# A change to a kernel

A Trainium2 kernel in raw Bass. Each change is traced through the code before it is run; then its result is given, and at the end why.

## The inputs

From the reference program:

~~~python
D_MODEL = 1024
BATCH = 1
SEQ = 2048
DEPTH = 1
DEC_BATCH = 1
DEC_SEQ = 64
PAST_LEN = 1024
CHUNK = 64
N_HEADS = 8
N_KV_HEADS = 2
HEAD_DIM = 64
Q_GROUP = N_HEADS // N_KV_HEADS
ATTN_WIDTH = N_HEADS * HEAD_DIM
KV_WIDTH = N_KV_HEADS * HEAD_DIM
WINDOW = 128
WINDOW_CHUNKS = WINDOW // CHUNK
CONV_CH = D_MODEL // 2
CONV_K = 31
MIX_WIDTH = ATTN_WIDTH + CONV_CH
IN_WIDTH = ATTN_WIDTH + 2 * KV_WIDTH + 2 * CONV_CH
N_BUCKETS = 32
MAX_DISTANCE = 128
N_GROUPS = 4
EXPERTS_PER_GROUP = 4
N_EXPERTS = N_GROUPS * EXPERTS_PER_GROUP
TOP_K = 2
D_EXPERT = D_MODEL // 4
ALPHA = (2 * DEPTH) ** 0.25
BETA = (8 * DEPTH) ** -0.25
LN_EPS = 1e-5
NEG_INF = -1e30
kernel_name = "hybrid_swa_conformer_hmoe_stream_step"
~~~

The reference program's inputs, by name, type and shape:

~~~text
x_prompt: float32 [1, 2048, 1024]
x_sample: float32 [1, 64, 1024]
cache_attn_k: float32 [1, 1, 128, 2, 64]
cache_attn_v: float32 [1, 1, 128, 2, 64]
state_conv: float32 [1, 1, 30, 512]
c_prompt: float32 [1, 1024]
c_sample: float32 [1, 1024]
rel_bias: float32 [32, 8]
w_ada: float32 [1, 1024, 6144]
b_ada: float32 [1, 6144]
w_in: float32 [1, 1024, 1792]
attn_sinks: float32 [1, 8]
w_dw: float32 [1, 31, 512]
b_dw: float32 [1, 512]
conv_ln_g: float32 [1, 512]
conv_ln_b: float32 [1, 512]
w_out: float32 [1, 1024, 1024]
ln1_g: float32 [1, 1024]
ln1_b: float32 [1, 1024]
w_group: float32 [1, 1024, 4]
b_group: float32 [1, 4]
w_erouter: float32 [1, 1024, 4, 4]
b_erouter: float32 [1, 4, 4]
w_gate: float32 [1, 16, 1024, 256]
w_up: float32 [1, 16, 1024, 256]
w_down: float32 [1, 16, 256, 1024]
ln2_g: float32 [1, 1024]
ln2_b: float32 [1, 1024]
~~~

## The kernel

This version passes the check below. Parts that the changes do not touch are left out, as marked.

~~~python
import math
from contextlib import ExitStack
import numpy as np
import concourse.bass as bass
from concourse import mybir
F32 = mybir.dt.float32
F16 = mybir.dt.float16
I32 = mybir.dt.int32
ALU = mybir.AluOpType
ACT = mybir.ActivationFunctionType
AX = mybir.AxisListType
P = 128
D = 1024
KD = D // P
SEQ = 2048
SMP = 64
HEADS = 8
KV = 2
GROUP = HEADS // KV
HD = 64
AW = HEADS * HD
KVW = KV * HD
CH = 512
CB = CH // P
TAPS = 31
HIST = TAPS - 1
# ... lines 27 to 31 left out
NG = 4
EPG = 4
NE = NG * EPG
DE = 256
KE = DE // P
NR = NG + NE
# ... lines 38 to 41 left out
W_SCALE = 64.0
# ... lines 43 to 46 left out
WEIGHT_RING = 4
# ... lines 48 to 61 left out
def count(per_tile, j, n=0):
    m, c = j
    return m * (2 * per_tile) + (c * per_tile + n)
def over_steps(eng, body, first=0, tiles=TILES):
    last = tiles // 2 * 2
# ... lines 67 to 73 left out
def is_tile(j, n):
    return isinstance(j[0], int) and j[1] == n
# ... lines 76 to 88 left out
def build(nc, a):
# ... lines 90 to 94 left out
    with ExitStack() as keep:
        def kept(name, shape, dt=F32):
            return keep.enter_context(nc.sbuf_tensor(name, shape, dt))
        K = {
            "ident": kept("ident", [P, P]),
            "mhalf": kept("mhalf", [P, 1]),
            "waited": keep.enter_context(nc.semaphore("waited")),
# ... lines 102 to 109 left out
        with ExitStack() as mixer:
            def held(name, shape, dt=F32):
                return mixer.enter_context(nc.sbuf_tensor(name, shape, dt))
            M = {
# ... lines 114 to 129 left out
        F = {
            "rows": kept("final_rows", [P, 4, D]),
            "x1": kept("x1", [P, 2, D]),
            "rows_loaded": keep.enter_context(nc.semaphore("final_rows_loaded")),
            "x1_loaded": [keep.enter_context(nc.semaphore(f"x1_loaded{n}")) for n in range(2)],
        }
        with ExitStack() as ring:
            def held(name, shape, dt=F32):
                return ring.enter_context(nc.sbuf_tensor(name, shape, dt))
            W = {
                "gate_up": held("w_gate_up_ring", [P, WEIGHT_RING, KD, 2, DE]),
                "down": held("w_down_ring", [P, WEIGHT_RING, KE, D]),
                "loaded": [ring.enter_context(nc.semaphore(f"w_loaded{n}")) for n in range(WEIGHT_RING)],
# ... lines 143 to 148 left out
ADA_COLS = 6 * D // ADA_CHUNKS
ADA_RING = 3
RAW_RING = 3
SPLITS_PER_CHUNK = 2
def setup(nc, a, K, M, vec_rows, bias_rows):
    with ExitStack() as ctx:
        def sb(name, shape, dt=F32):
            return ctx.enter_context(nc.sbuf_tensor(name, shape, dt))
# ... lines 157 to 177 left out
        ps_t = ctx.enter_context(nc.psum_tensor("ps_setup_t", [P, 4, P], F32))
        ps_u = ctx.enter_context(nc.psum_tensor("ps_setup_u", [P, 4, P], F32))
        ps_b = ctx.enter_context(nc.psum_tensor("ps_setup_b", [P, 512], F32))
        ps_mod = [ctx.enter_context(nc.psum_tensor(f"ps_mod{n}", [2, ADA_COLS], F32)) for n in range(2)]
        ps_ada = ctx.enter_context(nc.psum_tensor("ps_ada", [P, 48, 2], F32))
# ... lines 183 to 219 left out
        with nc.Block() as block:
# ... lines 221 to 252 left out
            def _(act):
# ... lines 254 to 264 left out
                def load_piece(i):
                    src, _, cols = pieces[i]
# ... lines 267 to 302 left out
            def _(pe):
# ... lines 304 to 306 left out
                def turn_small():
                    pe.wait_ge(small_loaded, 16 * 9)
                    pe.transpose(ps_u[:, 0, :], cache_k[:], K["ident"][:]).then_inc(history_turned, 1)
                    for c in range(CB):
                        mm = pe.transpose(ps_b[:, c * HIST:(c + 1) * HIST], conv_rows[:, c * P:(c + 1) * P], K["ident"][0:HIST, 0:HIST])
                    mm.then_inc(history_turned, 1)
                    pe.wait_ge(cols_ready, 1)
                    for c in range(CB):
                        mm = pe.transpose(ps_t[:, c, 0:TAPS], dw_rows[:, c * P:(c + 1) * P], K["ident"][0:TAPS, 0:TAPS])
# ... lines 316 to 319 left out
                def turn_mod(c):
                    pe.wait_ge(mod_row_ready, c + 1)
                    for b in range(ADA_COLS // P):
                        mm = pe.transpose(ps_ada[:, c * (ADA_COLS // P) + b, :], mod_rows[:, c % 2, b * P:(b + 1) * P], K["ident"][0:2, 0:2])
                    mm.then_inc(mod_turned, 1)
                for c in range(ADA_CHUNKS):
# ... lines 326 to 328 left out
                    for k in range(KD):
                        mm = pe.matmul(ps_mod[c % 2][:], c_silu[:, k:16:KD], w_ada[:, c % ADA_RING, k, :], start=(k == 0), stop=(k == KD - 1))
# ... lines 331 to 339 left out
            def _(dve):
                dve.wait_ge(tanh_ready, 1)
                dve.scalar_tensor_tensor(c_silu[:], c_tanh[:], 1.0, M["cols"][:, 0:16], ALU.add, ALU.mult).then_inc(c_ready, 1)
                dve.wait_ge(c_ready, 1)
                dve.tensor_scalar(c_silu[:], c_silu[:], 0.5, None, ALU.mult).then_inc(c_ready, 1)
                dve.tensor_scalar(M["cols"][:, CLN_G:B_DW], M["cols"][:, CLN_G:B_DW], 0.5, None, ALU.mult).then_inc(sink_ready, 1)
                dve.wait_ge(small_loaded, 16 * 9)
                dve.tensor_scalar(M["nsink"][:], M["sink"][:], -1.0, None, ALU.mult).then_inc(sink_ready, 1)
                split = 0
                for c in range(ADA_CHUNKS):
                    while split < min(len(pieces), SPLITS_PER_CHUNK * (c - 2)):
                        _, (hi, lo), cols = pieces[split]
                        dve.wait_ge(hi_ready, split + 1)
                        dve.scalar_tensor_tensor(lo, raw[:, split % RAW_RING, :cols], W_SCALE, hi, ALU.mult, ALU.subtract).then_inc(lo_ready, 1)
# ... lines 354 to 359 left out
                cols = M["cols"]
                b_ada = cols[:, B_ADA:B_ADA + 48].rearrange("p (b s) -> p b s", s=1).to_broadcast([P, 48, 2])
                dve.tensor_tensor(mod[:], ps_ada[:], b_ada, ALU.add).then_inc(mod_ready, 1)
                dve.wait_ge(mod_ready, 1)
                part = lambda n: mod[:, n * KD:(n + 1) * KD, :].rearrange("p k s -> p s k")
                col = lambda c: cols[:, c:c + KD].rearrange("p (s k) -> p s k", s=1).to_broadcast([P, 2, KD])
                dve.tensor_scalar(vec[:, 0], part(1), 1.0, None, ALU.add).then_inc(vec_ready, 1)
                dve.tensor_copy(vec[:, 1], part(0)).then_inc(vec_ready, 1)
                dve.tensor_scalar(vec[:, 2], part(2), 1.0, 1.0 / (ALPHA * W_SCALE), ALU.add, ALU.mult).then_inc(vec_ready, 1)
                dve.tensor_scalar(vec[:, 5], part(5), 1.0, 1.0 / ALPHA, ALU.add, ALU.mult).then_inc(vec_ready, 1)
                dve.tensor_scalar(onesc[:], part(4), 1.0, None, ALU.add).then_inc(vec_ready, 1)
                dve.wait_ge(vec_ready, 5)
                dve.tensor_tensor(vec[:, 3], onesc[:], col(LN1_G), ALU.mult).then_inc(vec_ready, 1)
                dve.tensor_tensor(vec[:, 4], onesc[:], col(LN1_B), ALU.mult).then_inc(vec_ready, 1)
                dve.wait_ge(vec_ready, 7)
                dve.tensor_tensor(vec[:, 4], vec[:, 4], part(3), ALU.add).then_inc(vec_ready, 1)
        nc.clear_and_free_semaphores(sems)
# ... lines 377 to 383 stand in the diff
    while True:
        at -= 2
        if at < 0:
# ... lines 387 to 394 left out
def mix(nc, a, K, M, vec_rows, hidden2, normed1):
    with ExitStack() as ctx:
        def sb(name, shape, dt=F32):
            return ctx.enter_context(nc.sbuf_tensor(name, shape, dt))
        def sem(name):
            return ctx.enter_context(nc.semaphore(name))
        ident, mhalf, waited = K["ident"], K["mhalf"], K["waited"]
# ... lines 402 to 405 left out
        hT = [sb(f"hT_{part}", [P, KD, P], F16) for part in ("hi", "lo")]
        q_tok = sb("q_tok", [P, AW])
        gate = sb("gate", [P, CH])
        qT = sb("qT", [P, 2, GROUP, P])
        y = sb("y", [P, 2, CB, P])
        probs = sb("probs", [P, HEADS, 2 * P])
        pT = sb("pT", [P, 2, 2, 2, P])
        o_tok = sb("o_tok", [P, AW])
        mixT = [sb(f"mixT_{part}", [P, KD, P], F16) for part in ("hi", "lo")]
        conv = sb("conv", [P, CB, P])
        y_tok = sb("y_tok", [P, CH])
        z_tanh = y_tok[:].rearrange("p (c t) -> p c t", c=CB)
        u_out = sb("u_out", [P, CH])
        v1 = sb("v1", [P, D])
        n1 = sb("n1", [P, D])
        h2 = sb("h2", [P, D])
        h2T = sb("h2T", [P, KD, P])
# ... lines 423 to 428 left out
        rden = sb("rden", [P, HEADS])
        y_stat = sb("y_stat", [P, 6])
        y_aggr = sb("y_aggr", [P, 2])
        y_small = sb("y_small", [P, 3])
        l_stat = sb("l_stat", [P, 2, 6])
# ... lines 434 to 442 stand in the diff
        in_rows_loaded = sem("in_rows_loaded")
        gate_row_loaded = sem("gate_row_loaded")
        ln_rows_loaded = sem("ln_rows_loaded")
# ... lines 446 to 449 left out
        proj_done = sem("proj_done")
# ... lines 451 to 459 left out
        out_done = sem("out_done")
# ... lines 461 to 464 left out
        q_ready = sem("q_ready")
        kv_ready = sem("kv_ready")
        gate_ready = sem("gate_ready")
        qT_ready = sem("qT_ready")
        kT_ready = sem("kT_ready")
        uT_ready = sem("uT_ready")
# ... lines 471 to 476 left out
        z_ready = sem("z_ready")
        z_tanh_ready = sem("z_tanh_ready")
        n1_ready = sem("n1_ready")
        out_copied = sem("out_copied")
# ... lines 481 to 487 left out
        o_ready = sem("o_ready")
        u_ready = sem("u_ready")
        taps_done = sem("taps_done")
# ... lines 491 to 499 left out
        logits_saved = sem("logits_saved")
        h_ready = sem("h_ready")
        residual_added = sem("residual_added")
        y_rstd_ready = sem("y_rstd_ready")
        l_rstd_ready = sem("l_rstd_ready")
        h2_ready = sem("h2_ready")
# ... lines 506 to 512 stand in the diff
                what, number, j = was
                s, per = emptied[what]
                pe.wait_ge(s, count(per, j, per if what == "z" else number + 1))
        def turn_bank(name, n):
            return turn[[(x, y) for x, y, _ in TURNS].index((name, n)) % 2]
        TAP_OPS = TAPS * CB
        TAP_CUTS = (10, 12, 13, 15, 22, 26, 28)
        Q0, K0, V0, A0, G0 = 0, AW, AW + KVW, AW + 2 * KVW, AW + 2 * KVW + CH
        with nc.Block() as block:
            @block.sync
            def _(sp):
                def row(n, seq):
                    return vec_rows[n, seq:seq + 1, :].to_broadcast([P, D])
                def load_x(j):
# ... lines 527 to 529 left out
                    src = a["x_sample"] if n == SMP else a["x_prompt"][prompt_rows(j), :]
                    sp.dma_start(x_h[:n, p, :], src).then_inc(x_loaded[p], 16)
# ... lines 532 to 539 left out
                def step(i):
# ... lines 541 to 546 left out
                    if (j := lagged(i, 2)) is not None:
# ... lines 548 to 550 left out
                        src = a["x_sample"] if n == SMP else a["x_prompt"][prompt_rows(j), :]
# ... lines 552 to 582 left out
            def _(pool):
# ... lines 584 to 591 left out
                def step(i):
# ... lines 593 to 608 left out
                    if (j := lagged(i, 3)) is not None:
# ... lines 610 to 623 left out
                        pool.tensor_tensor(n1[:n, :], n1[:n, :], ln1_rows[:n, 0, :], ALU.mult).then_inc(x1_ready, 1)
                        pool.wait_ge(x1_ready, count(2, j, 1))
                        pool.tensor_tensor(n1[:n, :], n1[:n, :], ln1_rows[:n, 1, :], ALU.add).then_inc(x1_ready, 1)
                    if (j := lagged(i, 2)) is not None:
                        n = rows_of(j)
                        pool.wait_ge(conv_hi_ready, count(1, j, 1))
                        pool.tensor_tensor(mixT[1][:, 4:8, :n], conv[:, :, :n], mixT[0][:, 4:8, :n], ALU.subtract).then_inc(convT_ready, 1)
# ... lines 631 to 638 left out
            def _(act):
                def step(i):
                    if (j := lagged(i, 0)) is not None:
                        p, n = j[1] % 2, rows_of(j)
                        if not (is_tile(j, 0) or is_tile(j, 1)):
                            act.wait_ge(kT_ready, count(1, j))
                            act.wait_ge(scores_done, count(4, j, -4))
                            act.copy(M["kT"][:, p, 0:P], M["kT"][:, 1 - p, P:2 * P]).then_inc(carried, 1)
# ... lines 647 to 649 left out
                            act.copy(M["vprev"][:, p, :], M["kv"][:, 1 - p, KVW:2 * KVW]).then_inc(carried, 1)
                            act.wait_ge(uT_ready, count(1, j))
                            act.wait_ge(taps_done, count(TAP_OPS, j, -TAP_OPS))
                            act.copy(M["uT"][:, p, :, 0:HIST], M["uT"][:, 1 - p, :, P:P + HIST]).then_inc(carried, 1)
                    if (j := lagged(i, 3)) is not None:
                        n = rows_of(j)
                        for h in range(2):
# ... lines 657 to 663 stand in the diff
                        if not is_tile(j, 0):
                            act.wait_ge(conv_ready, count(1, j))
                        act.activation(y_tok[:n, :].rearrange("p (c q) -> p c q", c=CB), turn_bank("y", 0)[:n, :, :], ACT.Identity,
                                       scale=y_small[:n, 1:2], bias=y_small[:n, 2:3]).then_inc(y_normed, 1)
                    if (j := lagged(i, 0)) is not None:
                        p, n = j[1] % 2, rows_of(j)
                        act.wait_ge(proj_done, count(4, j, 1))
# ... lines 671 to 677 stand in the diff
                        act.wait_ge(z_turned, count(1, j, 1))
                        if not is_tile(j, 0):
                            act.wait_ge(convT_ready, count(1, j))
                        for c in range(CB):
                            act.activation(conv[:, c, :n], turn_bank("z", 0)[:, c, :n], ACT.Identity,
                                           scale=M["cols"][:, CLN_G + c:CLN_G + c + 1],
                                           bias=M["cols"][:, CLN_B + c:CLN_B + c + 1]).then_inc(z_ready, 1)
                        act.wait_ge(z_ready, count(4, j, 4))
                        act.activation(z_tanh[:, :, :n], conv[:, :, :n], ACT.Tanh).then_inc(z_tanh_ready, 1)
# ... lines 687 to 693 stand in the diff
                        if not is_tile(j, 0):
                            act.wait_ge(n1_stored, count(16, j))
                            act.wait_ge(x1_ready, count(2, j))
                        act.activation(n1[:n, :], v1[:n, :], ACT.Identity, scale=l_small[:n, 1:2], bias=l_small[:n, 2:3]).then_inc(n1_ready, 1)
                    if (j := lagged(i, 0)) is not None:
# ... lines 699 to 702 left out
                        act.copy(qT[:, p, :, :n], turn_bank("q", 0)[:, :, :n]).then_inc(qT_ready, 1)
                        act.wait_ge(k_turned, count(1, j, 1))
                        act.copy(M["kT"][:, p, P:P + n], turn_bank("k", 0)[:, 0, :n]).then_inc(kT_ready, 1)
                    if (j := lagged(i, 2)) is not None:
                        n = rows_of(j)
                        act.wait_ge(conv_ready, count(1, j, 1))
                        if not is_tile(j, 0):
                            act.wait_ge(out_done, count(2, j))
                        act.copy(mixT[0][:, 4:8, :n], conv[:, :, :n]).then_inc(conv_hi_ready, 1)
# ... lines 712 to 720 left out
                        act.wait_ge(sink_arg_ready, count(1, j, 1))
                        act.activation(sink_exp[:n, :], sink_arg[:n, :], ACT.Exp).then_inc(sink_exp_ready, 1)
                    if (j := lagged(i, 0)) is not None:
                        p, n = j[1] % 2, rows_of(j)
# ... lines 725 to 731 stand in the diff
                            act.wait_ge(h2_turned, count(2, j, h + 1))
                            if h == 0 and not is_tile(j, 0):
                                act.wait_ge(logits_done, count(1, j))
                            act.copy(h2T[:, 4 * h:4 * h + 4, :n], turn_bank("h2", h)[:, :, :n]).then_inc(h2T_ready, 1)
                    if (j := lagged(i, 1)) is not None:
                        n = rows_of(j)
                        halves = halves_of(j)
                        for f in range(4):
# ... lines 740 to 742 left out
                            w = turn_bank("p", f)
                            for kt, rows_k in halves:
                                if len(halves) == 2 and rows_k == P and n == P:
                                    continue
                                last = act.copy(pT[:rows_k, f % 2, :, kt, :n], w[:rows_k, kt:4:2, :n])
                            if len(halves) == 2 and n == P:
                                last = act.copy(pT[:, f % 2].rearrange("p h k q -> p (h k) q"), w[:, :, :])
                            last.then_inc(pT_ready, 1)
                    if (j := lagged(i, 0)) is not None:
                        p, n = j[1] % 2, rows_of(j)
                        act.wait_ge(u_turned, count(1, j, 1))
                        if not (is_tile(j, 0) or is_tile(j, 1)):
                            act.wait_ge(taps_done, count(TAP_OPS, j, -TAP_OPS))
                        act.activation(M["uT"][:, p, :, HIST:HIST + n], turn_bank("u", 0)[:, :, :n], ACT.Copy, scale=0.5 / W_SCALE).then_inc(uT_ready, 1)
                        if is_tile(i, 0) or is_tile(i, TILES - 1):
                            if is_tile(i, TILES - 1):
                                act.wait_ge(cache_stored["sample"], 16 * 4)
                            act.activation(u_out[:n, :], gate[:n, :], ACT.Copy, scale=0.5 / W_SCALE).then_inc(u_out_ready, 1)
                    if (j := lagged(i, -1)) is not None:
                        n = rows_of(j)
                        for h in range(2):
                            act.wait_ge(x_turned, count(2, j, h + 1))
                            if h == 0 and not is_tile(j, 0):
                                act.wait_ge(proj_done, count(4, j))
                            act.copy(hT[0][:, 4 * h:4 * h + 4, :n], turn_bank("x", h)[:, :, :n]).then_inc(hT_hi_ready, 1)
                    if (j := lagged(i, 1)) is not None:
                        n = rows_of(j)
                        act.wait_ge(pv_done, count(4, j, 4))
                        act.wait_ge(rden_ready, count(1, j, 1))
                        if not is_tile(j, 0):
# ... lines 773 to 779 stand in the diff
                        act.wait_ge(o_turned, count(1, j, 1))
                        if not is_tile(j, 0):
                            act.wait_ge(out_done, count(2, j))
                        act.copy(mixT[0][:, 0:4, :n], turn_bank("o", 0)[:, :, :n]).then_inc(oT_hi_ready, 1)
                over_steps(act, step, first=-1)
            @block.vector
            def _(dve):
                def taps(j, first, last):
# ... lines 788 to 794 left out
                    for k in range(first, last):
                        for c in range(CB):
                            u = M["uT"][:, p, c, k:k + n]
# ... lines 798 to 807 stand in the diff
                        j, n = j1, rows_of(j1)
                        lo, hi = (P, 2 * P) if is_tile(j, 1) else (0, P + n)
                        if r == 0 and not is_tile(j, 0):
# ... lines 811 to 814 left out
                        for s in range(2):
                            h = 2 * r + s
                            ins = dve.tensor_tensor_reduce(probs[:n, h, lo:hi], score[r % 2][:n, s, lo:hi], M["bias"][:n, h, lo:hi],
                                                           1.0, -3e38, ALU.add, ALU.max, row_max[:n, h:h + 1])
                        ins.then_inc(scores_used, 1)
                    if j1 is not None:
                        taps(j1, 0, TAP_CUTS[0])
                    if j2 is not None:
                        j, n = j2, rows_of(j2)
                        dve.wait_ge(y_turned, count(1, j, 1))
                        dve.bn_stats(y_stat[:n, :], turn_bank("y", 0)[:n].rearrange("p c q -> p (c q)")).then_inc(y_stats, 1)
# ... lines 826 to 829 left out
                        dve.tensor_scalar(y_small[:n, 0:1], y_aggr[:n, 1:2], EPS, None, ALU.add).then_inc(y_stats, 1)
                    if j1 is not None:
                        score_round(0)
                    if j2 is not None:
                        j, n = j2, rows_of(j2)
                        dve.wait_ge(y_rstd_ready, count(1, j, 1))
                        dve.scalar_tensor_tensor(y_small[:n, 2:3], y_aggr[:n, 0:1], -1.0, y_small[:n, 1:2], ALU.mult, ALU.mult).then_inc(y_shift_ready, 1)
                        dve.wait_ge(oT_hi_ready, count(1, j, 1))
                        if not is_tile(j, 0):
                            dve.wait_ge(out_done, count(2, j))
                        dve.tensor_tensor(mixT[1][:, 0:4, :n], turn_bank("o", 0)[:, :, :n], mixT[0][:, 0:4, :n], ALU.subtract).then_inc(oT_ready, 1)
# ... lines 841 to 854 left out
                    if j1 is not None:
                        taps(j1, TAP_CUTS[1], TAP_CUTS[2])
                    if j3 is not None:
                        j, n = j3, rows_of(j3)
                        dve.wait_ge(l_rstd_ready, count(1, j, 1))
                        dve.scalar_tensor_tensor(l_small[:n, 2:3], l_aggr[:n, 0:1], -1.0, l_small[:n, 1:2], ALU.mult, ALU.mult).then_inc(l_shift_ready, 1)
                    if j2 is not None:
                        j, n = j2, rows_of(j2)
                        dve.wait_ge(z_tanh_ready, count(1, j, 1))
                        dve.scalar_tensor_tensor(conv[:, :, :n], z_tanh[:, :, :n], 1.0, conv[:, :, :n], ALU.add, ALU.mult).then_inc(conv_ready, 1)
                    if j1 is not None:
                        taps(j1, TAP_CUTS[2], TAP_CUTS[3])
                    if j1 is not None:
                        j, n = j1, rows_of(j1)
# ... lines 869 to 873 left out
                        dve.scalar_tensor_tensor(nmax[:n, :], row_max[:n, :], -1.0, M["nsink"][:n, :], ALU.mult, ALU.min).then_inc(nmax_ready, 1)
                        dve.wait_ge(nmax_ready, count(1, j, 1))
                        dve.tensor_tensor(sink_arg[:n, :], M["sink"][:n, :], nmax[:n, :], ALU.add).then_inc(sink_arg_ready, 1)
                    if j1 is not None:
                        taps(j1, TAP_CUTS[3], TAP_CUTS[4])
                    if j1 is not None:
                        j, n = j1, rows_of(j1)
                        dve.wait_ge(probs_ready, count(8, j, 8))
                        dve.wait_ge(sink_exp_ready, count(1, j, 1))
                        dve.tensor_tensor(den[:n, :], prob_sum[:n, :], sink_exp[:n, :], ALU.add).then_inc(den_ready, 1)
                        dve.wait_ge(den_ready, count(1, j, 1))
                        dve.reciprocal(rden[:n, :], den[:n, :]).then_inc(rden_ready, 1)
                    if j1 is not None:
                        taps(j1, TAP_CUTS[4], TAP_CUTS[5])
                    if j0 is not None:
# ... lines 889 to 900 stand in the diff
                    if j1 is not None:
                        taps(j1, TAP_CUTS[6], TAPS)
                    if (j := lagged(i, -1)) is not None:
                        n = rows_of(j)
                        for h in range(2):
                            dve.wait_ge(hT_hi_ready, count(2, j, h + 1))
                            if h == 0 and not is_tile(j, 0):
                                dve.wait_ge(proj_done, count(4, j))
                            k = slice(4 * h, 4 * h + 4)
                            dve.tensor_tensor(hT[1][:, k, :n], turn_bank("x", h)[:, :, :n], hT[0][:, k, :n], ALU.subtract).then_inc(hT_ready, 1)
                over_steps(dve, step, first=-1)
            @block.tensor
# ... lines 913 to 933 stand in the diff
                    if r == 0:
                        pe.wait_ge(qT_ready, count(1, j, 1))
                        pe.wait_ge(kT_ready, count(1, j, 1))
# ... lines 937 to 941 left out
                    for e in range(2):
                        g = (2 * r + e) % GROUP
                        mm = pe.matmul(score[r % 2][:n, e, lo:hi], qT[s * HD:(s + 1) * HD, p, g, :n],
                                       M["kT"][s * HD:(s + 1) * HD, p, lo:hi], start=True, stop=True)
                    mm.then_inc(scores_done, 1)
                def step(i):
                    j0, j1, j2, j3 = (lagged(i, lag) for lag in range(4))
                    if j2 is not None:
                        j, n = j2, rows_of(j2)
                        pe.wait_ge(taps_done, count(TAP_OPS, j, TAP_OPS))
                        turn_in(i, "y", 0, [(c, y[:, j[1] % 2, c, :n], P, n) for c in range(CB)], y_turned)
                    if j1 is not None:
                        score_round(j1, 0)
# ... lines 955 to 967 stand in the diff
                    if j0 is not None:
                        p, n = j0[1] % 2, rows_of(j0)
                        pe.wait_ge(q_ready, count(1, j0, 1))
# ... lines 971 to 990 stand in the diff
                        halves = halves_of(j)
# ... lines 992 to 1004 stand in the diff
                            pe.wait_ge(probs_ready, count(8, j, 2 * f + 2))
                            turn_in(i, "p", f, [(2 * e + kt, probs[:n, 2 * f + e, kt * P:kt * P + nk], n, nk)
                                                for e in range(2) for kt, nk in halves], p_turned)
# ... lines 1008 to 1010 left out
                    if j0 is not None:
                        n = rows_of(j0)
                        pe.wait_ge(u_ready, count(1, j0, 1))
                        turn_in(i, "u", 0, [(c, gate[:n, c * P:(c + 1) * P], n, P) for c in range(CB)], u_turned)
# ... lines 1015 to 1017 left out
                        for h in range(2):
                            turn_in(i, "x", h, [(c, x_h[:n, p, (4 * h + c) * P:(4 * h + c + 1) * P], n, P) for c in range(4)], x_turned)
                    if j2 is not None:
                        j, n = j2, rows_of(j2)
# ... lines 1022 to 1029 stand in the diff
                        turn_in(i, "o", 0, [(c, o_tok[:n, c * P:(c + 1) * P], n, P) for c in range(4)], o_turned)
                over_steps(pe, step, first=-1)
def load_expert(sp, a, W, e, b):
    if isinstance(e, int):
# ... lines 1034 to 1037 left out
    sp.dma_start(W["gate_up"][:, b, :, 0, :], gate_v.rearrange("(p k) f -> p k f", k=KD)).then_inc(W["loaded"][b], 16)
    sp.dma_start(W["gate_up"][:, b, :, 1, :], up_v.rearrange("(p k) f -> p k f", k=KD)).then_inc(W["loaded"][b], 16)
    sp.dma_start(W["down"][:, b, :, :], down_v.rearrange("(p k) n -> p k n", k=KE)).then_inc(W["loaded"][b], 16)
def route(nc, a, K, W):
    with ExitStack() as ctx:
        def sb(name, shape, dt=F32):
            return ctx.enter_context(nc.sbuf_tensor(name, shape, dt))
        def sem(name):
            return ctx.enter_context(nc.semaphore(name))
        T = TILES
        SLOT_RING = 4
        ident = K["ident"]
# ... lines 1050 to 1059 left out
        before = sb("equal_before", [P, T, EPG])
# ... lines 1061 to 1075 left out
        place = sb("place", [P, T, NE])
# ... lines 1077 to 1102 left out
        with nc.Block() as block:
# ... lines 1104 to 1142 left out
            def _(dve):
# ... lines 1144 to 1162 left out
                done(dve.tensor_tensor(picked[:].rearrange("p t e g -> p t g e"), K["logits"][:, :, NG:NR].rearrange("p t (g e) -> p t g e", g=NG),
                                       group_hot[:].rearrange("p t (g e) -> p t g e", e=1).to_broadcast([P, T, NG, EPG]), ALU.mult))
# ... lines 1165 to 1188 left out
                src, shift = 0, 1
                while shift < T + 1:
                    done(dve.tensor_copy(running[:, 1 - src, 0:shift, :], running[:, src, 0:shift, :]))
                    done(dve.tensor_tensor(running[:, 1 - src, shift:, :], running[:, src, shift:, :], running[:, src, 0:T + 1 - shift, :], ALU.add))
                    src, shift = 1 - src, 2 * shift
# ... lines 1194 to 1230 left out
def experts(nc, a, K, W, F, vec_rows, normed1, hidden2, expert_rows):
    with ExitStack() as ctx:
        def sb(name, shape, dt=F32):
            return ctx.enter_context(nc.sbuf_tensor(name, shape, dt))
        def sem(name):
            return ctx.enter_context(nc.semaphore(name))
        ident, waited = K["ident"], K["waited"]
# ... lines 1238 to 1243 left out
        gate = sb("expert_gate", [P, DE])
# ... lines 1245 to 1248 left out
        turn = [ctx.enter_context(nc.psum_tensor(f"eturn{n}", [P, 4, P], F32)) for n in range(2)]
        ps_up = [ctx.enter_context(nc.psum_tensor(f"ps_up{n}", [P, 2, DE], F32)) for n in range(2)]
        ps_act = ctx.enter_context(nc.psum_tensor("ps_act", [P, KE, P], F32))
# ... lines 1252 to 1265 left out
        gate_ready = sem("expert_gate_ready")
# ... lines 1267 to 1282 left out
        with nc.Block() as block:
# ... lines 1284 to 1422 left out
            def _(pe):
                def product(out, pairs, blocks):
                    for k in range(blocks):
                        for xp, wp in ((0, 0), (0, 1), (1, 0)):
                            x, w = pairs(k, xp, wp)
                            mm = pe.matmul(out, x, w, start=(k == 0 and xp == wp), stop=(k == blocks - 1 and xp == 1))
                    return mm
                def step(i):
# ... lines 1431 to 1439 left out
                    if turn_tile is not None:
                        j, c = turn_tile, turn_tile[1] % 2
                        pe.wait_ge(gathered[c], half(j) * 16 + 16)
                        for h in range(2):
                            if not is_tile(j, 0):
                                pe.wait_ge(rowsT_ready, count(2, j, h - 1))
                            for k in range(4):
                                mm = pe.transpose(turn[h][:, k, :], rows[:, c, 4 * h + k:D:KD], ident[:])
# ... lines 1448 to 1457 left out
                    if up_tile is not None:
# ... lines 1459 to 1462 left out
                        for k in range(KE):
                            mm = pe.transpose(ps_act[:, k, :], act_tok[:, k:DE:KE], ident[:])
# ... lines 1465 to 1472 left out
        ident, mhalf, waited = K["ident"], K["mhalf"], K["waited"]
# ... lines 1474 to 1646 left out
~~~

## The check

Each version is built for the chip and then run in the instruction-level simulator with its race detector on. The run must end, and the outputs must be finite and agree with the reference within bounds. A version can fail by a data race, a semaphore race, a deadlock, NaN or inf, wrong values, a read of memory that it has not written, or a refusal by the build. The simulator fills memory that was never written with NaN and refuses most reads of bytes that still belong to an earlier tile. The race detector takes semaphore waits and drains, with what follows from them, as order. Queue order serves between TensorE's matmuls and transposes, except in the row-tile case below; on another engine it does not order a compute instruction's write after an earlier compute instruction's read, whatever the distance. It also counts as data races, when nothing orders them, two engines on one PSUM bank and 32-partition quadrant, reads included; two matmuls from different row tiles of one tiling mode into one bank and quadrant; and two Pool instructions in which different Q7 cores both read or both write the same 16 partitions, the cores being counted from each operand's start partition. A wait on an engine's compute instruction covers its earlier compute instructions. Most reads of SBUF or PSUM bytes last written under another tensor's name are refused, padding included.

## Change 1, to the kernel above

~~~diff
--- before.py
+++ after.py
@@ -377,7 +377,8 @@
         nc.all_engine_barrier()
 TURNS = [("y", 0, 2), ("z", 0, 2), ("q", 0, 0), ("k", 0, 0), ("h2", 0, 3), ("h2", 1, 3),
          ("p", 0, 1), ("p", 1, 1), ("p", 2, 1), ("p", 3, 1), ("u", 0, 0), ("x", 0, -1), ("x", 1, -1), ("o", 0, 1)]
-OUTPUTS = [("lg", 0, 3), ("pv", 0, 1), ("out", 0, 2), ("out", 1, 2)]
+PROJ_BANK = {"q": 1, "kv": 0, "g": 2, "a": 1}
+OUT_BANK = {"lg": 0, "pv": 2, "out0": 0, "out1": 1}
 def before(ring, i, name, n):
     at = [(x, y) for x, y, _ in ring].index((name, n))
     m, c = i
@@ -434,9 +435,9 @@
         l_aggr = sb("l_aggr", [P, 2])
         l_small = sb("l_small", [P, 3])
         turn = [ctx.enter_context(nc.psum_tensor(f"turn{n}", [P, 4, P], F32)) for n in range(2)]
-        proj = [ctx.enter_context(nc.psum_tensor(f"proj{n}", [P, 512], F32)) for n in range(2)]
+        y_sum = ctx.enter_context(nc.psum_tensor("y_sum", [P, CB, P], F32))
         score = [ctx.enter_context(nc.psum_tensor(f"score{n}", [P, 2, 2 * P], F32)) for n in range(2)]
-        outp = [ctx.enter_context(nc.psum_tensor(f"outp{n}", [P, 512], F32)) for n in range(2)]
+        bank = [ctx.enter_context(nc.psum_tensor(f"bank{n}", [P, 512], F32)) for n in range(3)]
         x_loaded = [sem(f"x_loaded{n}") for n in range(2)]
         res_loaded = sem("res_loaded")
         rows_loaded = sem("rows_loaded")
@@ -506,7 +507,9 @@
         x1_ready = sem("x1_ready")
         emptied = {"x": (hT_ready, 2), "h2": (h2T_ready, 2), "q": (qT_ready, 1), "k": (kT_ready, 1),
                    "p": (pT_ready, 4), "o": (oT_ready, 1), "y": (y_normed, 1), "u": (uT_ready, 1),
-                   "z": (z_ready, 4), "lg": (logits_saved, 1), "pv": (o_ready, 1), "out": (out_copied, 2)}
+                   "z": (z_ready, 4)}
+        PB = {name: bank[n] for name, n in PROJ_BANK.items()}
+        OB = {name: bank[n] for name, n in OUT_BANK.items()}
         def wait_bank(pe, ring, i, name, n):
             was = before(ring, i, name, n)
             if was is not None:
@@ -657,7 +660,7 @@
                             act.wait_ge(out_done, count(2, j, h + 1))
                             if h == 0 and not is_tile(j, 0):
                                 act.wait_ge(n1_ready, count(1, j))
-                            act.copy(v1[:n, h * 512:(h + 1) * 512], outp[h][:n, :]).then_inc(out_copied, 1)
+                            act.copy(v1[:n, h * 512:(h + 1) * 512], OB[f"out{h}"][:n, :]).then_inc(out_copied, 1)
                     if (j := lagged(i, 2)) is not None:
                         n = rows_of(j)
                         act.wait_ge(y_shift_ready, count(1, j, 1))
@@ -671,7 +674,7 @@
                         if not is_tile(j, 0):
                             act.wait_ge(q_turned, count(1, j))
                         act.activation(q_tok[:n, :].rearrange("p (g s d) -> p s g d", g=GROUP, s=KV),
-                                       proj[0][:n, :].rearrange("p (s g d) -> p s g d", s=KV, g=GROUP),
+                                       PB["q"][:n, :].rearrange("p (s g d) -> p s g d", s=KV, g=GROUP),
                                        ACT.Copy, scale=HD ** -0.5 / W_SCALE).then_inc(q_ready, 1)
                     if (j := lagged(i, 2)) is not None:
                         n = rows_of(j)
@@ -687,7 +690,7 @@
                     if (j := lagged(i, 0)) is not None:
                         p, n = j[1] % 2, rows_of(j)
                         act.wait_ge(proj_done, count(4, j, 2))
-                        act.activation(M["kv"][:n, p, :], proj[1][:n, 0:2 * KVW], ACT.Copy, scale=1.0 / W_SCALE).then_inc(kv_ready, 1)
+                        act.activation(M["kv"][:n, p, :], PB["kv"][:n, 0:2 * KVW], ACT.Copy, scale=1.0 / W_SCALE).then_inc(kv_ready, 1)
                     if (j := lagged(i, 3)) is not None:
                         n = rows_of(j)
                         act.wait_ge(l_shift_ready, count(1, j, 1))
@@ -725,7 +728,7 @@
                         act.wait_ge(proj_done, count(4, j, 3))
                         if not is_tile(j, 0):
                             act.wait_ge(u_turned, count(1, j))
-                        act.activation(gate[:n, :], proj[0][:n, :], ACT.Tanh, scale=0.5 / W_SCALE).then_inc(gate_ready, 1)
+                        act.activation(gate[:n, :], PB["g"][:n, :], ACT.Tanh, scale=0.5 / W_SCALE).then_inc(gate_ready, 1)
                     if (j := lagged(i, 3)) is not None:
                         n = rows_of(j)
                         for h in range(2):
@@ -773,7 +776,7 @@
                             act.wait_ge(o_turned, count(1, j))
                         for h in range(HEADS):
                             cols = slice(h * HD, (h + 1) * HD)
-                            last = act.activation(o_tok[:n, cols], outp[1][:n, cols], ACT.Copy, scale=rden[:n, h:h + 1])
+                            last = act.activation(o_tok[:n, cols], OB["pv"][:n, cols], ACT.Copy, scale=rden[:n, h:h + 1])
                         last.then_inc(o_ready, 1)
                     if (j := lagged(i, 1)) is not None:
                         n = rows_of(j)
@@ -798,10 +801,13 @@
                             w = M["w_dw"][:, c, k:k + 1]
                             if k == 0:
                                 b = M["cols"][:, B_DW + c:B_DW + c + 1]
-                                dve.tensor_scalar(y[:, p, c, :n], u, w, b, ALU.mult, ALU.add).then_inc(taps_done, 1)
+                                if not is_tile(j, 0):
+                                    dve.wait_ge(taps_done, count(TAP_OPS, j, c + 1 - CB))
+                                dve.tensor_scalar(y_sum[:, c, :n], u, w, b, ALU.mult, ALU.add).then_inc(taps_done, 1)
                             else:
                                 dve.wait_ge(taps_done, count(TAP_OPS, j, (k - 1) * CB + c + 1))
-                                dve.scalar_tensor_tensor(y[:, p, c, :n], u, w, y[:, p, c, :n], ALU.mult, ALU.add).then_inc(taps_done, 1)
+                                total = y[:, p, c, :n] if k == TAPS - 1 else y_sum[:, c, :n]
+                                dve.scalar_tensor_tensor(total, u, w, y_sum[:, c, :n], ALU.mult, ALU.add).then_inc(taps_done, 1)
                 def step(i):
                     j3, j2, j1, j0 = (lagged(i, lag) for lag in (3, 2, 1, 0))
                     def score_round(r):
@@ -889,12 +895,12 @@
                         n = rows_of(j0)
                         dve.wait_ge(gate_ready, count(1, j0, 1))
                         dve.wait_ge(proj_done, count(4, j0, 4))
-                        dve.scalar_tensor_tensor(gate[:n, :], gate[:n, :], 1.0, proj[1][:n, :], ALU.add, ALU.mult).then_inc(u_ready, 1)
+                        dve.scalar_tensor_tensor(gate[:n, :], gate[:n, :], 1.0, PB["a"][:n, :], ALU.add, ALU.mult).then_inc(u_ready, 1)
                     if j3 is not None:
                         j, n = j3, rows_of(j3)
                         dve.wait_ge(logits_done, count(1, j, 1))
                         t = slice(j[1], j[1] + 1) if isinstance(j[0], int) else bass.ds(j[0] * 2 + j[1], 1)
-                        dve.tensor_tensor(K["logits"][:n, t, :].rearrange("p a b -> p (a b)"), outp[0][:n, 0:NR], M["b_router"][:n, :],
+                        dve.tensor_tensor(K["logits"][:n, t, :].rearrange("p a b -> p (a b)"), OB["lg"][:n, 0:NR], M["b_router"][:n, :],
                                           ALU.add).then_inc(logits_saved, 1)
                     if j1 is not None:
                         taps(j1, TAP_CUTS[5], TAP_CUTS[6])
@@ -913,21 +919,18 @@
             def _(pe):
                 def turn_in(i, name, n, parts, done):
                     wait_bank(pe, TURNS, i, name, n)
-                    bank = turn_bank(name, n)
+                    to = turn_bank(name, n)
                     for place, src, np_, nf in parts:
-                        mm = pe.transpose(bank[:nf, place, :np_], src, ident[:np_, :np_])
+                        mm = pe.transpose(to[:nf, place, :np_], src, ident[:np_, :np_])
                     mm.then_inc(done, 1)
                 def product(out, x, w, n, cols):
                     for k in range(KD):
                         for xp, wp in ((0, 0), (0, 1), (1, 0)):
                             mm = pe.matmul(out, x[xp][:, k, :n], w[wp][:, k, cols], start=(k == 0 and wp == xp), stop=(k == KD - 1 and xp == 1))
                     return mm
-                def project(j, g, bank, cols):
-                    if not is_tile(j, 0) or g >= 2:
-                        s, per = [(gate_ready, 0), (u_ready, 0), (q_ready, 1), (kv_ready, 1)][g]
-                        pe.wait_ge(s, count(1, j, per))
+                def project(j, name, cols):
                     n = rows_of(j)
-                    product(proj[bank][:n, 0:cols.stop - cols.start], hT, M["w_in"], n, cols).then_inc(proj_done, 1)
+                    product(PB[name][:n, 0:cols.stop - cols.start], hT, M["w_in"], n, cols).then_inc(proj_done, 1)
                 def score_round(j, r):
                     p, n = j[1] % 2, rows_of(j)
                     lo, hi = (P, 2 * P) if is_tile(j, 1) else (0, P + n)
@@ -955,13 +958,17 @@
                         score_round(j1, 1)
                     if j0 is not None:
                         pe.wait_ge(hT_ready, count(2, j0, 2))
-                        project(j0, 0, 0, slice(Q0, Q0 + AW))
+                        if j3 is not None:
+                            pe.wait_ge(out_copied, count(2, j3, 2))
+                        elif j1 is not None:
+                            pe.wait_ge(u_ready, count(1, j1, 1))
+                        project(j0, "q", slice(Q0, Q0 + AW))
                     if j2 is not None:
                         j, n = j2, rows_of(j2)
                         pe.wait_ge(y_normed, count(1, j, 1))
                         turn_in(i, "z", 0, [(c, y_tok[:n, c * P:(c + 1) * P], n, P) for c in range(CB)], z_turned)
                     if j0 is not None:
-                        project(j0, 1, 1, slice(K0, K0 + 2 * KVW))
+                        project(j0, "kv", slice(K0, K0 + 2 * KVW))
                     if j1 is not None:
                         score_round(j1, 2)
                         score_round(j1, 3)
@@ -971,20 +978,28 @@
                         turn_in(i, "q", 0, [(g, q_tok[:n, g * P:(g + 1) * P], n, P) for g in range(GROUP)], q_turned)
                         pe.wait_ge(kv_ready, count(1, j0, 1))
                         turn_in(i, "k", 0, [(0, M["kv"][:n, p, 0:KVW], n, P)], k_turned)
-                        project(j0, 2, 0, slice(G0, G0 + CH))
+                        if j2 is not None:
+                            pe.wait_ge(o_ready, count(1, j2, 1))
+                        elif j1 is not None:
+                            pe.wait_ge(gate_ready, count(1, j1, 1))
+                        project(j0, "g", slice(G0, G0 + CH))
                     if j3 is not None:
                         n = rows_of(j3)
                         pe.wait_ge(h2_ready, count(2, j3, 2))
                         for h in range(2):
                             turn_in(i, "h2", h, [(c, h2[:n, (4 * h + c) * P:(4 * h + c + 1) * P], n, P) for c in range(4)], h2_turned)
                     if j0 is not None:
-                        project(j0, 3, 1, slice(A0, A0 + CH))
+                        pe.wait_ge(q_ready, count(1, j0, 1))
+                        project(j0, "a", slice(A0, A0 + CH))
                     if j3 is not None:
                         n = rows_of(j3)
                         pe.wait_ge(h2T_ready, count(2, j3, 2))
-                        wait_bank(pe, OUTPUTS, i, "lg", 0)
+                        if j0 is not None:
+                            pe.wait_ge(kv_ready, count(1, j0, 1))
+                        else:
+                            pe.wait_ge(out_copied, count(2, j3, 1))
                         for k in range(KD):
-                            mm = pe.matmul(outp[0][:n, 0:NR], h2T[:, k, :n], M["w_router"][:, k, :], start=(k == 0), stop=(k == KD - 1))
+                            mm = pe.matmul(OB["lg"][:n, 0:NR], h2T[:, k, :n], M["w_router"][:, k, :], start=(k == 0), stop=(k == KD - 1))
                         mm.then_inc(logits_done, 1)
                     if j1 is not None:
                         j, p, n = j1, j1[1] % 2, rows_of(j1)
@@ -992,13 +1007,16 @@
                         def values(f):
                             pe.wait_ge(pT_ready, count(4, j, f + 1))
                             if f == 0:
-                                wait_bank(pe, OUTPUTS, i, "pv", 0)
+                                if j0 is not None:
+                                    pe.wait_ge(gate_ready, count(1, j0, 1))
+                                else:
+                                    pe.wait_ge(o_ready, count(1, j2, 1))
                             for e in range(2):
                                 h = 2 * f + e
                                 s = h // GROUP
                                 for x, (kt, nk) in enumerate(halves):
                                     v = M["kv"][:nk, p, KVW + s * HD:KVW + (s + 1) * HD] if kt else M["vprev"][:nk, p, s * HD:(s + 1) * HD]
-                                    mm = pe.matmul(outp[1][:n, h * HD:(h + 1) * HD], pT[:nk, f % 2, e, kt, :n], v,
+                                    mm = pe.matmul(OB["pv"][:n, h * HD:(h + 1) * HD], pT[:nk, f % 2, e, kt, :n], v,
                                                    start=(x == 0), stop=(x == len(halves) - 1))
                             mm.then_inc(pv_done, 1)
                         for f in range(4):
@@ -1022,8 +1040,16 @@
                         pe.wait_ge(oT_ready, count(1, j, 1))
                         pe.wait_ge(convT_ready, count(1, j, 1))
                         for h in range(2):
-                            wait_bank(pe, OUTPUTS, i, "out", h)
-                            product(outp[h][:n, :], mixT, M["w_out"], n, slice(h * 512, (h + 1) * 512)).then_inc(out_done, 1)
+                            if h == 0:
+                                if j3 is not None:
+                                    pe.wait_ge(logits_saved, count(1, j3, 1))
+                                else:
+                                    pe.wait_ge(kv_ready, count(1, j0, 1))
+                            elif j0 is not None:
+                                pe.wait_ge(u_ready, count(1, j0, 1))
+                            else:
+                                pe.wait_ge(out_copied, count(2, j3, 2))
+                            product(OB[f"out{h}"][:n, :], mixT, M["w_out"], n, slice(h * 512, (h + 1) * 512)).then_inc(out_done, 1)
                     if j1 is not None:
                         n = rows_of(j1)
                         pe.wait_ge(o_ready, count(1, j1, 1))
~~~

### Trace

1. Hunks in order.
 - The `OUTPUTS` ring goes; static maps come in: q, a and out1 on bank 1; kv, lg and out0 on bank 0; g and pv on bank 2.
 - PSUM: `proj` (2) and `outp` (2) become `y_sum` (1) and `bank` (3).
 - `emptied` loses lg, pv and out; `PB` and `OB` are added.
 - ACT reads of out, q, kv, g and pv, and DVE reads of a and lg, are renamed.
 - `taps` accumulates in `y_sum`; only k = 30 writes `y`. k = 0 gains a wait on `taps_done`.
 - PE: the local name `bank` becomes `to`; `project` loses its waits; explicit waits stand before q, g, a, lg, pv, out0 and out1.

2. Space. `y_sum` is 4·128·4 = 2048 bytes, one bank. Turn 2 + y_sum 1 + score 2 + bank 3 = 8 banks, and the old layout was 2+2+2+2 = 8. The Trainium skill gives PSUM 8 banks of 2 KiB per partition, so it fits exactly.

3. Are the tap operands legal? `scalar_tensor_tensor(total, u, w, y_sum[:, c, :n], ...)` has one PSUM tensor input; u is SBUF and w is an SBUF pointer scalar. The PSUM output is fp32. The Trainium skill's PSUM page allows VectorE one PSUM tensor input and 4-byte writes. Legal.

4. Order of the taps on `y_sum`. For k ≥ 1 the wait is `(k - 1) * CB + c + 1`, the number of the op that wrote the same c. For k = 0 of the next tile the last reader is k = 30, number 120+c+1 of 124 in the previous tile. The new wait is base + c+1-4, the same number: for tile 1 and c = 0, 124-3 = 121. The write after the earlier read is therefore semaphore-ordered. No other engine touches that bank. Tile 0 skips the wait and has no predecessor. With n = 64 in a short tile, k = 0 writes exactly the columns that k = 1..30 read.

5. Could k = 30's write of `y[:, p, c, :n]` overtake the PE's read of the tile two back? Before that op DVE passes `dve.wait_ge(y_turned, count(1, j, 1))` for j2, one tile behind j1, which covers two tiles behind. PE reads `y` after `taps_done` reaches the full 124. All of :n is written by k = 30 for every c. Closed.

6. Bank 0, PE order kv(i), lg(i-3), out0(i-2).
 - Step 0: kv(0) is first use; PE then waits `kv_ready` before turning k.
 - Step 1: the prior user is kv(0), whose `kv_ready` PE passed in step 0. Step 2: likewise kv(1).
 - Step 2 out0(0): j3 is None, so it waits `kv_ready(j0)`.
 - Step 3 kv(3): the last user is out0(0). kv carries no wait, but the q projection ahead of it has `pe.wait_ge(out_copied, count(2, j3, 2))` with j3 = 0, value 2, covering both halves. In a middle step i, j3 = i-3 is exactly the tile whose out ran in step i-1.
 - lg waits `kv_ready(j0)`; out0 waits `logits_saved(j3)`.
 - Tail, j0 None: lg follows out0(j3) of the previous step and waits `count(2, j3, 1)`, the first half. Right.

7. Bank 1, order q(i), a(i), out1(i-2).
 - Step 1 q(1): the prior user is a(0); the wait is `u_ready(j1)` = 1. Step 2: `u_ready` = 2 for a(1). Step 3 onward: `out_copied(j3, 2)`.
 - a waits `q_ready(j0)`; out1 waits `u_ready(j0)`, the DVE reader of a.
 - Tail: out1 follows out1(j3) and waits `out_copied` 2. Each reader is covered.

8. Bank 2, order g(i), pv(i-1).
 - Step 1: g(1) waits `gate_ready(0)`. Step 2: the prior user is pv(0), j2 = 0, with `o_ready` = 1. In a middle step j2 = i-2 is the tile whose pv ran in step i-1.
 - pv waits `gate_ready(j0)`. When the last tile's pv runs with j0 None, the prior user is pv(j2): `o_ready(j2)`.
 - o_ready is on the last of eight ACT copies, and a wait on it covers the earlier ones.

9. Do DVE and ACT meet on one shared bank? In bank 0, ACT reads kv, PE waits `kv_ready`, then writes lg, and `logits_done` releases DVE; PE then waits `logits_saved` before out0, which `out_done` opens to ACT. In bank 1 the chain q, a, out1 goes through `q_ready`, `proj_done` 4, `u_ready` and `out_done`. Transitive order separates them.

10. Accumulation bits. Only one group is open in a bank at a time: pv finishes both halves of one head before the next start, and router, projection and out products are consecutive. A `start` clearing a whole bank hits finished groups only, and those are already evacuated. Reads of kv (256 columns) and lg (NR columns) match what was written.

11. Removed waits. `project` dropped gate_ready, u_ready, q_ready and kv_ready; they guarded the old proj banks, and `hT` is guarded by ACT and DVE on `proj_done`. The order q, kv, g, a still gives values 1..4, matching the readers. Ring waits on out before pv guarded a shared bank no longer shared. mixT is still gated by `oT_ready` and `convT_ready`.

12. Deadlock? PE's q wait needs ACT's out copies at the top of the same step. They need `out_done` from the previous step, and ACT's visible waits ahead of them are on kT, scores, uT, taps and n1 of earlier steps. g needs last step's `o_ready`. a needs `q_ready`, from `proj_done` 1. pv needs `gate_ready(j0)`: ACT gets there after probs, and score rounds 2 and 3 precede g on PE. out0 needs `logits_saved`; DVE reaches it after `proj_done` 4 and `logits_done`, both issued earlier on PE, and `rden` needs only probs. No cycle in the printed lines. ACT lines 647-649 and 712-720 and DVE lines 841-854 are left out.

13. Names. All printed uses of `proj`, `outp` and `OUTPUTS` are replaced. `turn_in` uses `to`. `PB` and `OB` are defined before the blocks, and both views share one tensor name per bank, so stale-name reads do not arise. `count` with a negative n already has uses such as `count(4, j, -4)`.

14. Weighing. The riskiest access is kv's unguarded write to bank 0 over out0, closed by the `out_copied, count(2, j3, 2)` wait ahead of q on the same queue. Next is the k = 0 write of `y_sum`, closed by its new `taps_done` wait. No fault emerged; the forecast is a pass.

Verdict before the run: it passes the check (chance of passing: 90 in 100).

### Result

The version passed the check. It also gave the right result on a Trainium2 chip.

## Why change 1 passed

A near version failed with a data race:

~~~text
RaceCondition: Single-core race (core 0)
WRITE(y_sum) without proper synchronization with prior op READ(y_sum) which is DVE instruction #188, but this WRITE is only synchronized with DVE instructions through #187.
Prior Instruction I-1911 : DVE TensorScalarPtr wait:S[taps_done]>=117 out=[dt.float32@y_set:[[1024, 128], [1, 64]]] in=[dt.float32@uT_set+30:[[1264, 128], [1, 64]], dt.float32@w_dw_cols_set+30:[[124, 128], [1, 1]], dt.float32@y_sum_set:[[512, 128], [1, 64]]] op0=AluOpType.mult reverse0=False op1=AluOpType.add reverse1=False apply_transpose=False is_tensor_scalar_addr=False is_scalar_tensor_tensor=True is_tensor_tensor_scan=False negate_second_output=False  update:S[taps_done]++1
[cut]
~~~

From that version to this one:

~~~diff
--- before.py
+++ after.py
@@ -802,4 +802,6 @@
                             if k == 0:
                                 b = M["cols"][:, B_DW + c:B_DW + c + 1]
+                                if not is_tile(j, 0):
+                                    dve.wait_ge(taps_done, count(TAP_OPS, j, c + 1 - CB))
                                 dve.tensor_scalar(y_sum[:, c, :n], u, w, b, ALU.mult, ALU.add).then_inc(taps_done, 1)
                             else:
~~~

The easiest place to break is the reuse of the single `y_sum` bank. Tap k = 30 of a tile reads `y_sum[:, c, :n]`, and k = 0 of the next tile overwrites the same columns on the same engine. The check's text decides this: outside TensorE, queue order does not order a compute instruction's write after an earlier compute instruction's read.

The near version's message names that reader. Its wait `S[taps_done]>=117` is (30-1)·4+0+1, so it is k = 30, c = 0 of tile 0, op 121 of 124, writing `y`. The later taps k = 30 wait at most for (30-1)·4+3+1 = 120. That matches "only synchronized with DVE instructions through #187", one short of #188. The unnamed write is likely tile 1's k = 0, c = 0.

The passing version adds `dve.wait_ge(taps_done, count(TAP_OPS, j, c + 1 - CB))`: 124-3 = 121 for tile 1, c = 0, up to 124 for c = 3. Each is exactly the last reader of that c. Tile 0 has no predecessor.

The three shared banks hold by explicit waits. For example, `out_copied, count(2, j3, 2)` before q also protects kv, which follows on the PE queue. This version also gave the right result on the chip; the near version on a chip is not run.

The trace in hindsight. The forecast was right. Step 4 decided it, with the right numbers: reader 120+c+1, wait 121 for tile 1, c = 0.

Step 10 is false in "those are already evacuated": the eight heads of pv share bank 2, and ACT reads only after `pv_done` reaches 4 for the tile. Finished heads survive because `start` clears bits, not data, as the Trainium skill's PSUM page states.

Step 12 is false in "`rden` needs only probs": DVE also waits on `sink_exp_ready`, which ACT raises after `sink_arg_ready`. Step 12 also rested on left-out ACT and DVE lines; the finished run settles the deadlock doubt.

To carry over. When an in-place accumulator becomes one buffer reused by every tile on VectorE, check that the first write of the next tile waits for the number of the last op that read the same columns, since the checker does not take queue order for a compute instruction's write after a compute instruction's read.
